# A change to a kernel

A Trainium2 kernel in Tile for eight cores. Each change is traced through the code before it is run; then its result is given, and at the end why.

## The inputs

From the reference program:

~~~python
D_MODEL = 2048
BATCH = 1
SEQ = 256
DEPTH = 1
A_HEADS = 16
A_HEAD_DIM = 128
A_PATTERNS = ((128, 1), (512, 4), (2048, 16))
A_BLOCK = 128
A_WIDTH = A_HEADS * A_HEAD_DIM
B_HEADS = 16
Q_LORA = 512
KV_LORA = 512
QK_NOPE = 128
QK_ROPE = 64
V_HEAD = 128
ROPE_THETA = 10000.0
Q_BLOCK = 128
N_KEYS = 128
N_EXPERTS = N_KEYS * N_KEYS
PEER_HEADS = 8
PEER_QDIM = 256
PEER_TOPK = 16
PEER_CHUNK = 128
LN_EPS = 1e-5
RMS_EPS = 1e-6
ALPHA = (2.0 * DEPTH) ** 0.25
BETA = (8.0 * DEPTH) ** -0.25
NEG = -1e30
IN_SIZES = (A_WIDTH, A_WIDTH, A_WIDTH, Q_LORA, KV_LORA, QK_ROPE, 2 * D_MODEL)
IN_WIDTH = sum(IN_SIZES)
IN_SPLITS = tuple(int(v) for v in np.cumsum(IN_SIZES)[:-1])
kernel_name = 'hybrid_dilated_mla_peer_deepnorm'
~~~

The reference program's inputs, by name, type and shape, before any split over the cores:

~~~text
x: bfloat16 [1, 256, 2048]
w_in: bfloat16 [1, 2048, 11328]
b_gates: bfloat16 [1, 4096]
a_w_out: bfloat16 [1, 2048, 2048]
mla_q_norm: bfloat16 [1, 512]
mla_w_uq: bfloat16 [1, 512, 3072]
mla_kv_norm: bfloat16 [1, 512]
mla_w_ukv: bfloat16 [1, 512, 4096]
mla_w_out: bfloat16 [1, 2048, 2048]
w_out: bfloat16 [1, 2048, 2048]
ln1_g: bfloat16 [1, 2048]
ln1_b: bfloat16 [1, 2048]
peer_w_query: bfloat16 [1, 2048, 2048]
peer_sub_keys_1: bfloat16 [1, 128, 128]
peer_sub_keys_2: bfloat16 [1, 128, 128]
peer_expert_down: bfloat16 [1, 16384, 2048]
peer_expert_up: bfloat16 [1, 16384, 2048]
ln2_g: bfloat16 [1, 2048]
ln2_b: bfloat16 [1, 2048]
~~~

## The kernel

This version passes the check below. Parts that the changes do not touch are left out, as marked.

~~~python
import math
import ml_dtypes
import numpy as np
import concourse.bass as bass
import concourse.tile as tile
from concourse import mybir
F32 = mybir.dt.float32
BF = mybir.dt.bfloat16
F16 = mybir.dt.float16
U16 = mybir.dt.uint16
ALU = mybir.AluOpType
AF = mybir.ActivationFunctionType
AX = mybir.AxisListType
GROUPS = [list(range(8))]
ALPHA = 2.0 ** 0.25
KB = 1024
_CORES = ("core_a", "core_b", "hbm")
def input_shard_spec():
    return {
        "a_w_out": (None, None, _CORES),
        "mla_w_uq": (None, None, _CORES),
        "mla_w_ukv": (None, None, _CORES),
        "mla_w_out": (None, None, _CORES),
        "w_out": (None, _CORES, None),
        "peer_w_query": (None, None, _CORES),
        "peer_expert_down": (None, _CORES, None),
        "peer_expert_up": (None, _CORES, None),
    }
# ... lines 29 to 57 left out
def kernel(tc: tile.TileContext, ins: dict, outs: list) -> None:
    nc = tc.nc
    v, sc, te, gp, sy = nc.vector, nc.scalar, nc.tensor, nc.gpsimd, nc.sync
# ... lines 61 to 69 left out
    ):
        def at(off, shape, dt, name):
            return ar.tile(shape, dt, name=name, offset=int(off))
        bump = {"p": 36 * KB}
        slots = {}
        def early(shape, dt, name):
            size = int(np.prod(shape[1:])) * mybir.dt.size(dt)
            size = -(-size // 32) * 32
            t = at(bump["p"], shape, dt, name)
            bump["p"] += size
            assert bump["p"] <= 64 * KB, name
            return t
        def early2(shape, dt, name):
            n, offs = slots.setdefault(name, [0, []])
            if n < 2:
                offs.append(bump["p"])
                t = early(shape, dt, f"{name}{n}")
            else:
                t = at(offs[n % 2], shape, dt, f"{name}{n}")
            slots[name][0] += 1
            return t
        def rsqrt(y, x, tmp):
            I32 = mybir.dt.int32
            v.tensor_scalar(tmp.bitcast(I32), x.bitcast(I32), 1, None, op0=ALU.logical_shift_right)
            v.tensor_scalar(y.bitcast(I32), tmp.bitcast(I32), -1.0, 1597463007.0, op0=ALU.mult, op1=ALU.add)
            for _ in range(3):
                v.scalar_tensor_tensor(tmp, y, -0.5, y, op0=ALU.mult, op1=ALU.mult)
                v.tensor_tensor(tmp, tmp, x, op=ALU.mult)
                v.scalar_tensor_tensor(y, tmp, 1.5, y, op0=ALU.add, op1=ALU.mult)
        def mm(name="mm"):
            return pmm.tile([128, 512], F32, name="mm")
        def lg():
            return plg.tile([128, 512], F32, name="lg")
        def xchg(out, in_, **word):
            with tc.collective(replica_groups=GROUPS, shared_outs=[out], sems=1) as cc:
                (s,) = cc.sems
                cc.remote_dma_broadcast_einops(out, in_, remote_sem=s, **word)
                cc.wait_inc(s, 16, acquire=[out])
        class Group:
            def __init__(self, outs):
                self.block = tc.collective(replica_groups=GROUPS, shared_outs=[t[:] for t in outs], sems=len(outs))
                self.cc = self.block.__enter__()
                self.sems = list(self.cc.sems)
            def send(self, out, in_, **word):
                s = self.sems.pop(0)
                self.cc.remote_dma_broadcast_einops(out, in_, remote_sem=s, **word)
                self.cc.wait_inc(s, 16, acquire=[out])
            def close(self):
                self.block.__exit__(None, None, None)
        def load_rows(t, src):
            src = src.rearrange("(k p) c -> p k c", p=128)
            return [lambda k=k: sy.dma_start(out=t[:, k : k + 2], in_=src[:, k : k + 2]) for k in range(0, 16, 2)]
# ... lines 122 to 125 left out
        identf = sm.tile([128, 128], F32, name="identf")
# ... lines 127 to 131 left out
        identb = sm.tile([128, 128], BF, name="identb")
        identh = sm.tile([128, 128], F16, name="identh")
        onesf = sm.tile([128, 128], F32, name="onesf")
        gp.memset(onesf[:], 1.0 / 2048)
        onesb = sm.tile([128, 2], BF, name="onesb")
        gp.memset(onesb[:], 1.0)
        cmask = sm.tile([128, 128], BF, name="cmask")
# ... lines 139 to 143 left out
        iota16 = sm.tile([128, 16], F16, name="iota16")
# ... lines 145 to 150 left out
        def load_win(t, col, eng=sy):
            src = w_in[:, col].rearrange("(a b j q) c -> a q j b c", a=4, b=8, q=2)
            for a in range(4):
                for q in range(2):
                    eng.dma_start(out=t[32 * a : 32 * a + 32, :, q, :], in_=src[a, q])
# ... lines 156 to 161 left out
        vrow = sm.tile([4, 128], BF, name="vrow")
        nrow = sm.tile([8, 128], BF, name="nrow")
# ... lines 164 to 167 left out
        lrow = sm.tile([32, 256], BF, name="lrow")
# ... lines 169 to 179 left out
        load_win(wv[:], bass.ds(pid * 256 + 4096, 256))
        ed = ins["peer_expert_down"][0].rearrange("(e c j) (a d) -> e a j c d", c=4, j=32, a=4)
        EdT, nats = {}, {}
        def load_ed(et):
            nat = at((152, 156, 184, 188, 152, 156, 184, 188, 96, 118, 122, 152, 156, 184, 188, 96)[et] * KB, [128, 4, 512], BF, f"nat{et}")
            for a in range(4):
                sy.dma_start(out=nat[32 * a : 32 * a + 32], in_=ed[et, a])
            nats[et] = nat
        abias = at(149 * KB, [128, 1536], BF, "abias")
        ab_d = nc.inline_tensor(_alibi_tables(), name="c_alibi")
        sy.dma_start(out=abias[:], in_=ab_d[:][bass.ds(pid, 1)].rearrange("o p f -> (o p) f"))
        uq = at(142 * KB, [128, 4, 384], BF, "uq")
        sy.dma_start(out=uq[:], in_=ins["mla_w_uq"][0].rearrange("(k p) c -> p k c", p=128))
        rope_d = nc.inline_tensor(_rope_table(), name="c_rope")
        rope = early([64, 576], F32, "rope")
        sy.dma_start(out=rope[:], in_=rope_d[:])
        ropec, ropes, swp = rope[:, 0:256], rope[:, 256:512], rope[:, 512:576]
        krows = sm.tile([128, 2, 128], BF, name="krows")
        for m in range(2):
            sy.dma_start(out=krows[:, m, :], in_=ins[f"peer_sub_keys_{m + 1}"][0])
        load_ed(0)
        ukv = at(145 * KB, [128, 4, 512], BF, "ukv")
        sy.dma_start(out=ukv[:], in_=ins["mla_w_ukv"][0].rearrange("(k p) c -> p k c", p=128))
        load_win(wg[0][:], bass.ds(pid * 256 + 7232, 256))
        load_ed(1)
        load_win(wg[1][:], bass.ds(pid * 256 + 7232 + 2048, 256))
        load_ed(2)
        load_ed(3)
        awo = at(64 * KB, [128, 16, 256], BF, "awo")
        mwo = at(72 * KB, [128, 16, 256], BF, "mwo")
        wout = at(80 * KB, [128, 2, 2048], BF, "wout")
        wq = at(88 * KB, [128, 8, 2, 256], BF, "wq")
        wq_s = ins["peer_w_query"][0].rearrange("(a b j q) c -> a j b (q c)", a=4, b=8, q=2)
        after = {
            3: load_rows(awo, ins["a_w_out"][0]),
            5: load_rows(mwo, ins["mla_w_out"][0]),
            6: [
                lambda k=k, q=q: sy.dma_start(
                    out=wout[:, k, q : q + 512], in_=ins["w_out"][0][128 * k : 128 * k + 128, q : q + 512]
                )
                for q in range(0, 2048, 512)
                for k in range(2)
            ],
            7: [
                lambda a=a, b=b: sy.dma_start(
                    out=wq[32 * a : 32 * a + 32, b : b + 4].rearrange("p b q c -> p b (q c)"), in_=wq_s[a][:, b : b + 4]
                )
                for a in range(4)
                for b in range(0, 8, 4)
            ],
        }
        for f in after[3]:
            f()
        chunks = {"n": 0, "limit": 9}
        def blocks(out, lo, src):
            v.transpose(
                out[:].rearrange("p b t q -> p b (t q)").bitcast(F32)[:, :, lo : lo + 32],
                src.bitcast(F32).rearrange("p (b j) -> p b j", j=32),
            )
        def tr_to(n):
            tr(max(0, n - chunks["n"]))
        def tr(n):
            for _ in range(n):
                et, c = divmod(chunks["n"], 4)
                if et >= chunks["limit"]:
                    return
                if c == 0:
                    EdT[et] = at(4 * et * KB, [128, 8, 128, 2], BF, f"EdT{et}")
                blocks(EdT[et], 32 * c, nats[et][:, c, :])
                chunks["n"] += 1
                if c == 3 and et < 4:
                    load_ed(et + 4)
                    for f in after.get(et + 4, ()):
                        f()
                    if et == 3:
                        for n in range(8, 11):
                            load_ed(n)
                elif c == 3 and et < 9:
                    load_ed(et + 7)
        xT = at(160 * KB, [128, 8, 256, 2], BF, "xT")
        for c in range(8):
            blocks(xT, 32 * c, xn[:, c, :])
        v.tensor_copy(identb[:], identf[:])
        vecs = sm.tile([128, 76], F32, name="vecs")
        pst = ptp.tile([128, 1024], BF, name="tp")
        te.transpose(pst[:, 0:8], nrow[:], identb[0:8, 0:8])
        v.tensor_copy(vecs[:, 68:76], pst[:, 0:8])
        gown = sm.tile([128, 1], F32, name="gown")
        v.tensor_copy(gown[:], vecs[:, bass.ds(pidv + 68, 1)])
        bgh = sm.tile([128, 4], F32, name="bgh")
        TILES = [(b, q) for b in range(8) for q in range(2)]
        def proj(out, w, lo, width):
            for n, (b, q) in enumerate(TILES):
                te.matmul(out, w[:, b, q, lo : lo + width], xT[:, b, :, q], start=n == 0, stop=n == 15)
        csend = early([128, 130], F32, "csend")
        ps = mm()
# ... lines 276 to 283 left out
        for hh in range(2):
# ... lines 285 to 287 left out
            if hh == 1:
# ... lines 289 to 296 left out
                sel16f = sm.tile([128, 16], F32, name="sel16f")
# ... lines 298 to 300 left out
                sel16 = sm.tile([128, 16], F16, name="sel16")
                v.tensor_copy(sel16[:], sel16f[:])
                tpv = ptp.tile([128, 1024], BF, name="tp")
                te.transpose(tpv[:, 64:68], vrow[:], identb[0:4, 0:4])
                for q in range(2):
                    te.transpose(tpv[:, 32 * q : 32 * q + 32], lrow[:, q::2], identb[0:32, 0:32])
                v.tensor_scalar(bgh[:], tpv[:, 64:68], 0.5, None, op0=ALU.mult)
                v.tensor_copy(
                    vecs[:, 0:64].rearrange("p (n b q) -> p q n b", n=4, q=2),
                    tpv[:, 0:64].rearrange("p (q n b) -> p q n b", q=2, n=4),
                )
                xown = sm.tile([128, 16, 32], F32, name="xown")
                for it in range(2):
                    for q in range(2):
                        v.tensor_scalar(
                            xown[:].rearrange("p (b q) (i t) -> p q i b t", q=2, i=2)[:, q, it],
                            xT[:, :, bass.ds(pidv * 16 + 128 * it, 16), q], ALPHA, None, op0=ALU.mult,
                        )
        for hh in range(2):
            ps = mm()
            proj(ps[:, 0:256], wqk[1], 128 * hh, 128)
            sc.copy(kT[:, hh, :], ps[:, 0:256])
        for t in range(2):
            ps = mm()
            for n, (b, q) in enumerate(TILES):
                te.matmul(
                    ps[:, 0:256], xT[:, b, 128 * t : 128 * t + 128, q], wv[:, b, q, :], start=n == 0, stop=n == 15
                )
            sc.copy(vA[:, t, :], ps[:, 0:256])
        crec = [crecv[:, r, 0:128].bitcast(F16) for r in range(8)]
        ab = abias[:].rearrange("p (s h c) -> p s h c", s=2, h=2)
        asend = sm.tile([128, 2, 256], F16, name="asend")
        bsend = [sm.tile([128, 2, 128], F16, name=f"bsend{it}") for it in range(2)]
        qn = early([128, 2, 256], F16, "qn")
        kn = early([128, 2, 256], F16, "kn")
        qr = early([64, 2, 256], F16, "qr")
        krr = early([64, 256], F16, "krr")
        vB = early([128, 2, 256], F16, "vB")
        rms = early([128, 2, 2], F32, "rms")
        rsc = early([128, 2], F32, "rsc")
        units = [(br, hh, it) for br in "AB" for it in range(2) for hh in range(2)]
        state = {}
        def step1(u):
            br, hh, it = units[u]
            L = 128 * (it + 1)
            tk = slice(128 * it, 128 * it + 128)
            ps = lg()
            m = wk.tile([128, 4], F32, name="sm_m")
            if br == "A":
                lo = 0 if it == 0 else 128
                te.matmul(ps[:, 0:L], qT[:, hh, tk], kT[:, hh, 0:L], start=True, stop=False)
                te.matmul(ps[:, 0:L], identb[:], ab[:, 0, hh, lo : lo + L], start=False, stop=False)
                te.matmul(ps[:, 0:L], identb[:], ab[:, 1, hh, lo : lo + L], start=False, stop=True)
                scale = 1.0
            else:
                te.matmul(ps[:, 0:L], qn[:, hh, tk], kn[:, hh, 0:L], start=True, stop=False)
                te.matmul(ps[:, 0:L], qr[:, hh, tk], krr[:, 0:L], start=False, stop=False)
                te.matmul(ps[:, L - 128 : L], identb[:], cmask[:], start=False, stop=True)
                scale = rsc[:, it : it + 1]
            v.reduce_max(m[:, 0:1], ps[:, 0:L], axis=AX.X)
            v.tensor_scalar(m[:, 1:2], m[:, 0:1], scale, -1.0, op0=ALU.mult, op1=ALU.mult)
            e = early2([128, 256], F32, "sm_e")
            sc.activation(e[:, 0:L], ps[:, 0:L], AF.Exp, bias=m[:, 1:2], scale=scale, accum_out=m[:, 2:3])
            state[u] = [m, e]
        def step2(u):
            br, hh, it = units[u]
            L = 128 * (it + 1)
            m, e = state[u]
            v.reciprocal(m[:, 3:4], m[:, 2:3])
            p = early2([128, 256], F16, "sm_p")
            v.tensor_scalar(p[:, 0:L], e[:, 0:L], m[:, 3:4], None, op0=ALU.mult)
            state[u] = p
        def step3(u):
            br, hh, it = units[u]
            L = 128 * (it + 1)
            p = state[u]
            tp = ptp.tile([128, 1024], F16, name="tp")
            for jt in range(it + 1):
                te.transpose(tp[:, 128 * jt : 128 * jt + 128], p[:, 128 * jt : 128 * jt + 128], identh[:])
            pt = early2([128, 256], F16, "sm_pt")
            sc.copy(pt[:, 0:L], tp[:, 0:L])
            state[u] = pt
        def step4(u):
            br, hh, it = units[u]
            pt = state[u]
            vt = vA if br == "A" else vB
            out = asend[:, hh, 128 * it : 128 * it + 128] if br == "A" else bsend[it][:, hh, :]
            ps = mm()
            for jt in range(it + 1):
                te.matmul(
                    ps[:, 0:128], vt[:, jt, 128 * hh : 128 * hh + 128], pt[:, 128 * jt : 128 * jt + 128],
                    start=jt == 0, stop=jt == it,
                )
            v.tensor_copy(out, ps[:, 0:128])
# ... lines 395 to 397 left out
        rkb = early([128, 256], F32, "rkb")
        def rope_apply(out, src, w, tmp):
            n = w // 256
            ps = mm()
            te.matmul(ps[0:64, 0:w], swp, src, start=True, stop=True)
            def rest():
                v.tensor_tensor(
                    tmp.rearrange("p (n t) -> p n t", n=n), ps[0:64, 0:w].rearrange("p (n t) -> p n t", n=n),
                    ropes.unsqueeze(1).to_broadcast([64, n, 256]), op=ALU.mult,
                )
                v.tensor_tensor(
                    src.rearrange("p (n t) -> p n t", n=n), src.rearrange("p (n t) -> p n t", n=n),
                    ropec.unsqueeze(1).to_broadcast([64, n, 256]), op=ALU.mult,
                )
                v.tensor_tensor(out, src, tmp, op=ALU.add)
            later.append(rest)
        def f_kr():
            ps = mm()
            proj(ps[0:64, 0:256], wkr, 0, 64)
            sc.copy(krf[:], ps[0:64, 0:256])
        diag = early([128, 256], F32, "diag")
        def f_rms():
            ss = early([128, 2, 2], F32, "ss")
            v.tensor_reduce(
                ss[:], crecv[:, :, 128:130].rearrange("p (g r) t -> p g t r", g=2), axis=AX.X, op=ALU.add,
            )
            rmt = early([128, 2, 2], F32, "rmt")
            v.tensor_scalar(ss[:], ss[:], 1.0 / 512, 1e-6, op0=ALU.mult, op1=ALU.add)
            flat = lambda t: t[:].rearrange("p a b -> p (a b)")
            rsqrt(flat(rms), flat(ss), flat(rmt))
            v.tensor_scalar(rsc[:], rms[:, 0, :], 192.0 ** -0.5, None, op0=ALU.mult)
            for t in range(2):
                v.tensor_scalar(
                    diag[:, 128 * t : 128 * t + 128], identf[:], rms[:, 1, t : t + 1], 2048.0,
                    op0=ALU.mult, op1=ALU.mult,
                )
        def f_qr():
            ps = mm()
            for hh in range(2):
                for k in range(4):
                    te.matmul(
                        ps[0:64, 256 * hh : 256 * hh + 256], uq[:, k, 192 * hh + 128 : 192 * hh + 192],
                        crec[k], start=k == 0, stop=k == 3,
                    )
            sc.copy(qrf[:], ps[0:64, :])
        def f_rkb():
            ps = mm()
            te.matmul(ps[:, 0:256], onesf[:], diag[:], start=True, stop=True)
            sc.copy(rkb[:], ps[:, 0:256])
        def f_qn(hh):
            ps = mm()
            for k in range(4):
                te.matmul(ps[:, 0:256], uq[:, k, 192 * hh : 192 * hh + 128], crec[k], start=k == 0, stop=k == 3)
            sc.copy(qn[:, hh, :], ps[:, 0:256])
        def f_kn(hh):
            ps = mm()
            for k in range(4):
                te.matmul(ps[:, 0:256], ukv[:, k, 256 * hh : 256 * hh + 128], crec[4 + k], start=k == 0, stop=k == 3)
            later.append(lambda: v.tensor_tensor(kn[:, hh, :], ps[:, 0:256], rkb[:], op=ALU.mult))
        ukv_v = ukv[:].rearrange("p k (h c) -> p k h c", h=2)
        def f_v(t):
            ps = mm()
            for k in range(4):
                te.matmul(
                    ps[:, 0:256].rearrange("p (h c) -> p h c", h=2), crec[4 + k][:, 128 * t : 128 * t + 128],
                    ukv_v[:, k, :, 128:256], start=k == 0, stop=k == 3,
                )
            sc.activation(vB[:, t, :], ps[:, 0:256], AF.Copy, scale=rms[:, 1, t : t + 1])
        gates = sm.tile([128, 4, 256], F16, name="gates")
        later = []
        def f_gate(n):
            hf, m = divmod(n, 2)
            ps = mm()
            proj(ps[:, 0:256], wg[hf], 128 * m, 128)
            th = early2([128, 256], F32, "th")
            sc.activation(th[:], ps[:, 0:256], AF.Tanh, bias=bgh[:, n : n + 1], scale=0.5)
            later.append(lambda: v.tensor_scalar(gates[:, n, :], th[:], 0.5, 0.5, op0=ALU.mult, op1=ALU.add))
        def f_rope():
            rope_apply(qr[:].rearrange("p h t -> p (h t)"), qrf[:], 512, rt1[:])
            rope_apply(krr[:], krf[:], 256, rt1[:, 0:256])
        wo_out = []
        def f_ya(m):
            if m == 0:
                wo_out.append(mm())
            ps = wo_out[0]
            for k in range(16):
                te.matmul(
                    ps[:, 256 * m : 256 * m + 256], awo[:, k, 128 * m : 128 * m + 128],
                    arecv[:, k // 2, 256 * (k % 2) : 256 * (k % 2) + 256], start=k == 0, stop=k == 15,
                )
        fill = [
            [f_kr], [f_qr, f_rkb, lambda: f_qn(0), lambda: f_qn(1), f_rope],
            [lambda: f_kn(0), lambda: f_kn(1), lambda: f_v(0)], [lambda: f_v(1), lambda: f_gate(0)],
            [lambda: f_gate(1)], [lambda: f_gate(2)], [lambda: f_gate(3)], [], [lambda: f_ya(0)], [],
        ]
        arecv = at(168 * KB, [128, 8, 512], F16, "arecv")
        brecv = [at((176 + 4 * it) * KB, [128, 8, 2, 128], F16, f"brecv{it}") for it in range(2)]
        mr = [at((102 + 4 * it) * KB, [128, 2048], F16, f"mr{it}") for it in range(2)]
        hT = [at((110 + 4 * it) * KB, [128, 8, 16, 16], F16, f"hT{it}") for it in range(2)]
        rrecv = [sm.tile([128, 48], F16, name=f"rrecv{it}") for it in range(2)]
        group = Group([arecv, *brecv, *mr, *hT, rrecv[0]])
        def send_b(it):
            group.send(
                brecv[it][:].rearrange("p r h t -> p r (h t)"), bsend[it][:].rearrange("p h t -> p (h t)"),
                repeat="R p f -> S p R f",
            )
        f_rms()
        for u in range(10):
            if 1 <= u <= 8:
                step2(u - 1)
            if u < 8:
                step1(u)
            now, later[:] = list(later), []
            if u in (5, 7, 8, 9):
                step4(u - 2)
            if u == 5:
                group.send(arecv[:], asend[:].rearrange("p h t -> p (h t)"), repeat="R p f -> S p R f")
            if u == 7:
                send_b(0)
            if u < 9:
                for f in fill[u]:
                    f()
            tr((0, 0, 1, 2, 2, 2, 2, 1, 0, 0)[u])
            for f in now:
                f()
            if 2 <= u < 7 and u != 5:
                step4(u - 2)
            if 1 <= u <= 8:
                step3(u - 1)
            tr((0, 2, 1, 2, 2, 2, 2, 1, 0, 0)[u])
        send_b(1)
        def small(off, shape, dt, name):
            return at(off * KB, shape, dt, name)
        warm = sm.tile([128, 1], F32, name="warm")
        sc.activation(warm[:], onesf[:, 0:1], AF.Sqrt)
        f_ya(1)
        KT = sm.tile([128, 2, 128], BF, name="KT")
        tp = ptp.tile([128, 1024], BF, name="tp")
        for m in range(2):
            te.transpose(tp[:, 128 * m : 128 * m + 128], krows[:, m, :], identb[:])
        v.tensor_copy(KT[:].rearrange("p m k -> p (m k)"), tp[:, 0:256])
        iot = at(140 * KB, [128, 128, 16], F16, "iot")
        gp.iota(iot[:], pattern=[[1, 128], [0, 16]], base=0, channel_multiplier=0, allow_small_or_imprecise_dtypes=True)
        gv = gates[:].rearrange("p (h m) t -> p h m t", h=2)
        ps = wo_out[0]
        tA = small(128, [128, 2, 256], F32, "tA")
        v.tensor_tensor(tA[:], ps[:].rearrange("p (m t) -> p m t", m=2), gv[:, 0], op=ALU.mult)
        chunks["limit"] = 16
        tr_to(24)
        tT = small(132, [128, 2, 256], F16, "tT")
        yb = [mm(), mm()]
        def f_yb(it, m):
            for k in range(16):
                te.matmul(
                    yb[it][:, 128 * m : 128 * m + 128], mwo[:, k, 128 * m : 128 * m + 128],
                    brecv[it][:, k // 2, k % 2, :],
                    start=k == 0, stop=k == 15,
                )
        for it in range(2):
            f_yb(it, 0)
            f_yb(it, 1)
            tk = slice(128 * it, 128 * it + 128)
            tB = small(130 + it, [128, 2, 128], F32, f"tB{it}")
            v.tensor_tensor(tB[:], yb[it][:, 0:256].rearrange("p (m t) -> p m t", m=2), gv[:, 1, :, tk], op=ALU.mult)
            v.tensor_tensor(tT[:, :, tk], tA[:, :, tk], tB[:], op=ALU.add)
            ms = small(144 + 4 * it, [128, 8, 2, 4, 32], F16, f"ms{it}")
            for a in range(4):
                ps = mm()
                for k in range(2):
                    te.matmul(ps[:], tT[:, k, tk], wout[:, k, 512 * a : 512 * a + 512], start=k == 0, stop=k == 1)
                src = ps[:].rearrange("p (b j q) -> p b q j", j=32, q=2)
                if it == 1 or a % 2 == 0:
                    sc.copy(ms[:, :, :, a, :], src)
                else:
                    v.tensor_copy(ms[:, :, :, a, :], src)
            group.send(mr[it][:], ms[:].rearrange("p b q a j -> p (b q a j)"), rearrange="R (S t) f -> S (R t) f")
            tr_to(28 + 4 * it)
        def norm_sums(r, r2off, svoff, name):
            r2 = small(r2off, [128, 16, 16], F32, f"r2_{name}")
            sv = small(svoff, [128, 32], F32, f"sv_{name}")
            sc.activation(r2[:], r[:], AF.Square)
            v.tensor_reduce(sv[:, 0:16], r[:].rearrange("p b t -> p t b"), axis=AX.X, op=ALU.add)
            v.tensor_reduce(sv[:, 16:32], r2[:].rearrange("p b t -> p t b"), axis=AX.X, op=ALU.add)
            return r2, sv
        def norm_apply(r, r2, svs, mvoff, n, name, last):
            mv = small(mvoff, [128, 4, 16], F32, f"mv_{name}")
            ps = lg()
            for k, sv in enumerate(svs):
                te.matmul(ps[:, 0:32], onesf[:], sv, start=k == 0, stop=k == len(svs) - 1)
            v.tensor_copy(mv[:, 0, :], ps[:, 0:16])
            v.tensor_tensor(mv[:, 2, :], mv[:, 0, :], mv[:, 0, :], op=ALU.mult)
            v.scalar_tensor_tensor(mv[:, 2, :], ps[:, 16:32], 1e-5, mv[:, 2, :], op0=ALU.add, op1=ALU.subtract)
            sc.activation(mv[:, 3, :], mv[:, 2, :], AF.Sqrt)
            g = vecs[:, 32 * n : 32 * n + 16].unsqueeze(2).to_broadcast([128, 16, 16])
            bvec = vecs[:, 32 * n + 16 : 32 * n + 32].unsqueeze(2).to_broadcast([128, 16, 16])
            v.tensor_tensor(r[:], r[:], mv[:, 0:1, :].to_broadcast([128, 16, 16]), op=ALU.subtract)
            v.tensor_tensor(r2[:], r[:], g, op=ALU.mult)
            v.reciprocal(mv[:, 3, :], mv[:, 3, :])
            v.tensor_tensor(r2[:], r2[:], mv[:, 3:4, :].to_broadcast([128, 16, 16]), op=ALU.mult)
            last(r2, bvec)
        h32 = sm.tile([128, 2, 16, 16], F32, name="h32")
        xown_v = xown[:].rearrange("p b (i t) -> p b i t", i=2)
        r2s = []
        for it in range(2):
            ps = lg()
            for b in range(16):
                te.matmul(
                    ps[:, 16 * b : 16 * b + 16], mr[it][:, 128 * b : 128 * b + 128], sel16[:], start=True, stop=True
                )
            rowt = small(133 + it, [128, 16, 16], F32, f"rowt{it}")
            v.tensor_tensor(
                rowt[:], ps[:, 0:256].rearrange("p (b t) -> p b t", b=16), xown_v[:, :, it, :], op=ALU.add,
            )
            hs = small(139 + 0.5 * it, [128, 16, 16], F16, f"hs{it}")
            r2, sv = norm_sums(rowt, 135 + it, 137 + it, f"a{it}")
            def ln1_last(tmp, bvec, hs=hs):
                v.tensor_tensor(hs[:], tmp[:], bvec, op=ALU.add)
            norm_apply(rowt, r2, [sv[:]], 137.25 + it, 0, f"a{it}", ln1_last)
            group.send(
                hT[it][:].rearrange("p r b t -> p r (b t)"), hs[:].rearrange("p b t -> p (b t)"), repeat="R p f -> S p R f"
            )
            r2s.append(r2)
        tr_to(44)
        for it in range(2):
            v.tensor_tensor(
                h32[:, it], r2s[it][:], vecs[:, 16:32].unsqueeze(2).to_broadcast([128, 16, 16]), op=ALU.add
            )
        def query(it):
            base = 128 + 6 * it
            qs = small(base, [128, 2, 128], F16, f"qs{it}")
            ps = mm()
            for m in range(2):
                for n, (b, q) in enumerate(TILES):
                    te.matmul(
                        ps[:, 128 * m : 128 * m + 128].rearrange("p (r t) -> p r t", r=8),
                        wq[:, b, q, 128 * m : 128 * m + 128], hT[it][:, :, n, :], start=n == 0, stop=n == 15,
                    )
            sc.copy(qs[:].rearrange("p m t -> p (m t)"), ps[:, 0:256])
            return qs
        def scores(it, qs):
            base = 128 + 6 * it
            ps = lg()
            for m in range(2):
                te.matmul(ps[:, 128 * m : 128 * m + 128], qs[:, m, :], KT[:, m, :], start=True, stop=True)
            S0 = small(base + 1, [128, 2, 128], F32, f"S0{it}")
            sc.copy(S0[:].rearrange("p n k -> p (n k)"), ps[:, 0:256])
            S1 = small(base + 2, [128, 2, 128], F32, f"S1{it}")
            top = sm.tile([128, 2, 16], F32, name=f"top{it}")
            tix = sm.tile([128, 2, 16], U16, name=f"tix{it}")
            for n in range(2):
                v.max(top[:, n, 0:8], S0[:, n, :])
                v.max_index(tix[:, n, 0:8], top[:, n, 0:8], S0[:, n, :])
                tr(1)
                v.match_replace(out=S1[:, n, :], in_to_replace=top[:, n, 0:8], in_values=S0[:, n, :], imm_value=-3.0e38)
                tr(1)
                v.max(top[:, n, 8:16], S1[:, n, :])
                tr(1)
                v.max_index(tix[:, n, 8:16], top[:, n, 8:16], S1[:, n, :])
            tixf = sm.tile([128, 2, 16], F16, name=f"tixf{it}")
            v.tensor_copy(tixf[:], tix[:])
            C0 = small(base + 3, [128, 16, 16], F32, f"C0{it}")
            v.tensor_tensor(
                C0[:], top[:, 0, :].unsqueeze(2).to_broadcast([128, 16, 16]),
                top[:, 1, :].unsqueeze(1).to_broadcast([128, 16, 16]), op=ALU.add,
            )
            C1 = small(base + 4, [128, 256], F32, f"C1{it}")
            ts = sm.tile([128, 16], F32, name=f"ts{it}")
            pos = sm.tile([128, 16], U16, name=f"pos{it}")
            cf = C0[:].rearrange("p a b -> p (a b)")
            tr(2)
            v.max(ts[:, 0:8], cf)
            tr(1)
            v.max_index(pos[:, 0:8], ts[:, 0:8], cf)
            v.match_replace(out=C1[:], in_to_replace=ts[:, 0:8], in_values=cf, imm_value=-3.0e38)
            tr(1)
            v.max(ts[:, 8:16], C1[:])
            tr(1)
            v.max_index(pos[:, 8:16], ts[:, 8:16], C1[:])
            return tixf, ts, pos
        def decode(it, tixf, ts, pos):
            base = 128 + 6 * it
            rinfo = sm.tile([128, 3, 16], F16, name=f"rinfo{it}")
            gz = sm.tile([128, 4], F32, name=f"gz{it}")
            ge = sm.tile([128, 16], F32, name=f"ge{it}")
            v.tensor_scalar(gz[:, 0:1], ts[:, 0:1], -1.0, None, op0=ALU.mult)
            sc.activation(ge[:], ts[:], AF.Exp, bias=gz[:, 0:1], accum_out=gz[:, 1:2])
            pu = sm.tile([128, 2, 16], U16, name=f"pu{it}")
            pf = sm.tile([128, 2, 16], F16, name=f"pf{it}")
            v.tensor_scalar(pu[:, 0], pos[:], 4, None, op0=ALU.logical_shift_right)
            v.tensor_scalar(pu[:, 1], pos[:], 15, None, op0=ALU.bitwise_and)
            v.tensor_copy(pf[:], pu[:])
            eq = small(base + 5, [128, 2, 16, 16], F16, f"eq{it}")
            v.tensor_tensor(
                eq[:], pf[:].unsqueeze(3).to_broadcast([128, 2, 16, 16]),
                iota16[:].unsqueeze(1).unsqueeze(1).to_broadcast([128, 2, 16, 16]), op=ALU.is_equal,
            )
            v.tensor_tensor(eq[:], eq[:], tixf[:].unsqueeze(2).to_broadcast([128, 2, 16, 16]), op=ALU.mult)
            with nc.allow_low_precision("one-hot pick of an integer below 128"):
                v.tensor_reduce(rinfo[:, 0:2, :], eq[:], axis=AX.X, op=ALU.add)
            v.reciprocal(gz[:, 2:3], gz[:, 1:2])
            v.tensor_scalar(rinfo[:, 2, :], ge[:], gz[:, 2:3], None, op0=ALU.mult)
            return rinfo
        def route(it, rinfo):
            rsend = sm.tile([16, 8, 48], F16, name=f"rsend{it}")
            tp = ptp.tile([128, 1024], F16, name="tp")
            for q in range(3):
                te.transpose(tp[0:16, 128 * q : 128 * q + 128], rinfo[:, q, :], identh[:])
            v.tensor_copy(
                rsend[:].rearrange("k s (q t) -> k s q t", q=3),
                tp[0:16, 0:384].rearrange("k (q s t) -> k s q t", q=3, s=8),
            )
            (xchg if it else group.send)(rrecv[it][:], rsend[:], rearrange="R p S f -> S (R p) f")
            if it == 0:
                group.close()
            return rrecv[it]
        def onehots(it, rrecv):
            oh2 = small(144, [128, 128, 16], F16, f"oh2{it}")
            oh1 = small(148, [128, 128, 16], F16, f"oh1{it}")
            def rb(q):
                return rrecv[:, 16 * q : 16 * q + 16].unsqueeze(1).to_broadcast([128, 128, 16])
            v.tensor_tensor(oh2[:], rb(1), iot[:], op=ALU.is_equal)
            v.tensor_tensor(oh1[:], rb(0), iot[:], op=ALU.is_equal)
            v.tensor_tensor(oh1[:], oh1[:], rb(2), op=ALU.mult)
            return oh2, oh1
        def gate_matrix(it, oh2, oh1):
# ... lines 723 to 734 left out
            G = Gs[it]
# ... lines 736 to 741 left out
        AT = [small(160 + 4 * it, [128, 16, 8, 16], F16, f"AT{it}") for it in range(2)]
        Eu = {}
        ETS = [*range(8, 14), 14, 15, 1, 2, 0, 3, 4, 5, 6, 7]
        def load_up(lo, hi):
            for et in ETS[lo:hi]:
                off = (96, 100, 104, 118, 122, 152, 156, 0)[et] if et < 8 else 64 + 4 * (et - 8)
                Eu[et] = at(off * KB, [128, 2048], BF, f"Eu{et}")
                for q in range(0, 2048, 1024):
                    sy.dma_start(
                        out=Eu[et][:, q : q + 1024],
                        in_=ins["peer_expert_up"][0][128 * et : 128 * et + 128, q : q + 1024],
                    )
        def down(it, g, after={}):
            ps = mm()
            for et in range(4 * g, 4 * g + 4):
                o = ps[:, 128 * (et % 4) : 128 * (et % 4) + 128].rearrange("p (r t) -> p r t", r=8)
                for n, (b, q) in enumerate(TILES):
                    te.matmul(o, EdT[et][:, b, :, q], hT[it][:, :, n, :], start=n == 0, stop=n == 15)
                after.get(et - 4 * g, lambda: None)()
            sc.activation(AT[it][:, 4 * g : 4 * g + 4].rearrange("p e r t -> p (e r t)"), ps[:], AF.Gelu)
        def weigh(it, G):
            Gv = G[:].rearrange("p r i t -> p i r t")
            for q in range(4):
                d = AT[it][:, 4 * q : 4 * q + 4]
                v.tensor_tensor(d, d, Gv[:, 4 * q : 4 * q + 4], op=ALU.mult)
        def up(it, c, ys, n0):
            ps = mm()
            for et in ETS:
                te.matmul(
                    ps[:].rearrange("p (a f) -> p a f", a=4), AT[it][:, et].rearrange("p r t -> p (r t)"),
                    Eu[et][:].rearrange("p (a c f) -> p c a f", a=4, c=4)[:, c], start=et == ETS[0], stop=et == ETS[-1],
                )
            dst = ys[:, n0 : n0 + 4].rearrange("p (b q) a j -> p q a b j", q=2)
            src = ps[:].rearrange("p (a b j q) -> p q a b j", a=4, b=2, q=2)
            sc.copy(dst[:, 0], src[:, 0])
            v.tensor_copy(dst[:, 1], src[:, 1])
        def send(it, c, n, ys):
            yr = yrs[it, c]
            last.send(yr[:], ys[:].rearrange("p n a j -> p (n a j)"), rearrange="R (S t) f -> S (R t) f")
            return yr
        def gather(it, c, n, yr, rfin, r2, sv):
            ps = lg()
            w = 4 * n
# ... lines 785 to 797 left out
        out_v = outs[0][0].rearrange("(i r t) (a f) -> i a t r f", i=2, r=8, a=8)
        def ln2(it, rfin, r2, svs):
            base = 128 + 4 * it
            oT = small(base + 3, [128, 4, 2, 16, 2], BF, f"oT{it}")
            def last(tmp, bvec):
                for q in range(2):
                    v.tensor_tensor(
                        oT[:].rearrange("p c s t q -> p q s c t")[:, q],
                        tmp[:].rearrange("p (s c q) t -> p q s c t", s=2, q=2)[:, q],
                        bvec.rearrange("p (s c q) t -> p q s c t", s=2, q=2)[:, q], op=ALU.add,
                    )
            norm_apply(rfin, r2, svs, base + 2.5, 1, f"b{it}", last)
            oN = small(base + 3.5, [128, 256], BF, f"oN{it}")
            v.transpose(oN[:].bitcast(F32), oT[:].rearrange("p c s t q -> p (c s t q)").bitcast(F32))
            return oN
        def finish(it, oN):
            orc = orcs[it]
            last.send(orc[:], oN[:], repeat="R p f -> S p R f")
            for a in range(8):
                (sy if it == 0 else (sy, sc, sy, sc, sy, sc, gp, gp)[a]).dma_start(out=out_v[it, a], in_=orc[16 * a : 16 * a + 16])
        send_G = {0: xchg}
        load_up(0, 6)
        qs0 = query(0)
        got = {}
        down(0, 0, {0: lambda: got.update(a=scores(0, qs0))})
        qs1 = query(1)
        load_up(6, 10)
        down(0, 1, {0: lambda: got.update(i=decode(0, *got["a"]))})
        tr(64)
        load_up(10, 16)
        down(0, 2, {1: lambda: got.update(r=route(0, got["i"])), 2: lambda: got.update(a=scores(1, qs1))})
        down(0, 3)
        oh = onehots(0, got["r"])
        down(1, 0)
        ri1 = decode(1, *got["a"])
        down(1, 1, {3: lambda: got.update(g=gate_matrix(0, *oh))})
        G0 = got["g"]
        down(1, 2, {1: lambda: got.update(r=route(1, ri1))})
        weigh(0, G0)
        oh = onehots(1, got["r"])
        down(1, 3)
        yrs = {
            (i, c): small(off, [128, 512 * n], F16, f"yr{i}{c}")
            for i, c, n, off in ((0, 0, 4, 4), (1, 0, 2, 8), (1, 2, 1, 10), (1, 3, 1, 11))
        }
        orcs = [small(12 + 4 * it, [128, 8, 256], BF, f"orc{it}") for it in range(2)]
        last = Group([Gs[1], yrs[0, 0], yrs[1, 0], yrs[1, 2], orcs[0], yrs[1, 3], orcs[1]])
        send_G[1] = last.send
        sc.activation(warm[:], onesf[:, 0:1], AF.Sqrt)
        ys = small(168, [128, 16, 4, 32], F16, "ys0")
        for c in range(4):
# ... lines 849 to 855 left out
        r2 = [small(129 + 4 * it, [128, 16, 16], F32, f"r2_b{it}") for it in range(2)]
        sv = [small(130 + 4 * it, [128, 4, 32], F32, f"sv_b{it}") for it in range(2)]
# ... lines 858 to 878 left out
~~~

## The check

Each version is built for the chip and then run in the instruction-level simulator with its race detector on. The run must end, and the outputs must be finite and agree with the reference within bounds. A version can fail by a data race, a semaphore race, a deadlock, NaN or inf, wrong values, a read of memory that it has not written, or a refusal by the build. The simulator fills memory that was never written with NaN and refuses most reads of bytes that still belong to an earlier tile. Tile gives a tile its slot at its first write; tiles of one tag take their slots in the order in which the code first writes them, while other ready work may be reordered; a deadlock over slots is found when the kernel is built.

## Change 1, to the kernel above

~~~diff
--- before.py
+++ after.py
@@ -203,24 +203,21 @@
         load_win(wg[0][:], bass.ds(pid * 256 + 7232, 256))
         load_ed(1)
         load_win(wg[1][:], bass.ds(pid * 256 + 7232 + 2048, 256))
-        load_ed(2)
-        load_ed(3)
         awo = at(64 * KB, [128, 16, 256], BF, "awo")
         mwo = at(72 * KB, [128, 16, 256], BF, "mwo")
         wout = at(80 * KB, [128, 2, 2048], BF, "wout")
         wq = at(88 * KB, [128, 8, 2, 256], BF, "wq")
         wq_s = ins["peer_w_query"][0].rearrange("(a b j q) c -> a j b (q c)", a=4, b=8, q=2)
+        first = load_rows(awo, ins["a_w_out"][0]) + load_rows(mwo, ins["mla_w_out"][0])
         after = {
-            3: load_rows(awo, ins["a_w_out"][0]),
-            5: load_rows(mwo, ins["mla_w_out"][0]),
-            6: [
+            3: [
                 lambda k=k, q=q: sy.dma_start(
                     out=wout[:, k, q : q + 512], in_=ins["w_out"][0][128 * k : 128 * k + 128, q : q + 512]
                 )
                 for q in range(0, 2048, 512)
                 for k in range(2)
             ],
-            7: [
+            5: [
                 lambda a=a, b=b: sy.dma_start(
                     out=wq[32 * a : 32 * a + 32, b : b + 4].rearrange("p b q c -> p b (q c)"), in_=wq_s[a][:, b : b + 4]
                 )
@@ -228,8 +225,12 @@
                 for b in range(0, 8, 4)
             ],
         }
+        for f in first:
+            f()
+        load_ed(2)
         for f in after[3]:
             f()
+        load_ed(3)
         chunks = {"n": 0, "limit": 9}
         def blocks(out, lo, src):
             v.transpose(
@@ -329,7 +330,7 @@
             sc.copy(vA[:, t, :], ps[:, 0:256])
         crec = [crecv[:, r, 0:128].bitcast(F16) for r in range(8)]
         ab = abias[:].rearrange("p (s h c) -> p s h c", s=2, h=2)
-        asend = sm.tile([128, 2, 256], F16, name="asend")
+        asend = [sm.tile([128, 2, 128], F16, name=f"asend{it}") for it in range(2)]
         bsend = [sm.tile([128, 2, 128], F16, name=f"bsend{it}") for it in range(2)]
         qn = early([128, 2, 256], F16, "qn")
         kn = early([128, 2, 256], F16, "kn")
@@ -338,7 +339,7 @@
         vB = early([128, 2, 256], F16, "vB")
         rms = early([128, 2, 2], F32, "rms")
         rsc = early([128, 2], F32, "rsc")
-        units = [(br, hh, it) for br in "AB" for it in range(2) for hh in range(2)]
+        units = [(br, hh, it) for it in range(2) for br in "AB" for hh in range(2)]
         state = {}
         def step1(u):
             br, hh, it = units[u]
@@ -384,7 +385,7 @@
             br, hh, it = units[u]
             pt = state[u]
             vt = vA if br == "A" else vB
-            out = asend[:, hh, 128 * it : 128 * it + 128] if br == "A" else bsend[it][:, hh, :]
+            out = (asend if br == "A" else bsend)[it][:, hh, :]
             ps = mm()
             for jt in range(it + 1):
                 te.matmul(
@@ -475,32 +476,79 @@
         def f_rope():
             rope_apply(qr[:].rearrange("p h t -> p (h t)"), qrf[:], 512, rt1[:])
             rope_apply(krr[:], krf[:], 256, rt1[:, 0:256])
-        wo_out = []
-        def f_ya(m):
-            if m == 0:
-                wo_out.append(mm())
-            ps = wo_out[0]
-            for k in range(16):
-                te.matmul(
-                    ps[:, 256 * m : 256 * m + 256], awo[:, k, 128 * m : 128 * m + 128],
-                    arecv[:, k // 2, 256 * (k % 2) : 256 * (k % 2) + 256], start=k == 0, stop=k == 15,
-                )
+        gv = gates[:].rearrange("p (h m) t -> p h m t", h=2)
+        tA, yb = {}, {}
+        def small(off, shape, dt, name):
+            return at(off * KB, shape, dt, name)
+        def f_ya(it):
+            ps = mm()
+            for m in range(2):
+                for k in range(16):
+                    te.matmul(
+                        ps[:, 128 * m : 128 * m + 128], awo[:, k, 128 * m : 128 * m + 128],
+                        arecv[it][:, k // 2, k % 2, :], start=k == 0, stop=k == 15,
+                    )
+            tA[it] = small(128 + it, [128, 2, 128], F32, f"tA{it}")
+            v.tensor_tensor(
+                tA[it][:], ps[:, 0:256].rearrange("p (m t) -> p m t", m=2), gv[:, 0, :, 128 * it : 128 * it + 128],
+                op=ALU.mult,
+            )
+        def f_yb(it, ms):
+            if it not in yb:
+                yb[it] = mm()
+            for m in ms:
+                for k in range(16):
+                    te.matmul(
+                        yb[it][:, 128 * m : 128 * m + 128], mwo[:, k, 128 * m : 128 * m + 128],
+                        brecv[it][:, k // 2, k % 2, :], start=k == 0, stop=k == 15,
+                    )
+        def f_t(it):
+            tk = slice(128 * it, 128 * it + 128)
+            tB = small(130 + it, [128, 2, 128], F32, f"tB{it}")
+            v.tensor_tensor(tB[:], yb[it][:, 0:256].rearrange("p (m t) -> p m t", m=2), gv[:, 1, :, tk], op=ALU.mult)
+            tT = small(132 + 0.5 * it, [128, 2, 128], F16, f"tT{it}")
+            v.tensor_tensor(tT[:], tA[it][:], tB[:], op=ALU.add)
+            yb[it] = tT
+        def f_mix(it):
+            tT = yb[it]
+            ms = small(144 + 4 * it, [128, 8, 2, 4, 32], F16, f"ms{it}")
+            for a in range(4):
+                ps = mm()
+                for k in range(2):
+                    te.matmul(ps[:], tT[:, k, :], wout[:, k, 512 * a : 512 * a + 512], start=k == 0, stop=k == 1)
+                src = ps[:].rearrange("p (b j q) -> p b q j", j=32, q=2)
+                if it == 1 or a % 2 == 0:
+                    sc.copy(ms[:, :, :, a, :], src)
+                else:
+                    v.tensor_copy(ms[:, :, :, a, :], src)
+            group.send(mr[it][:], ms[:].rearrange("p b q a j -> p (b q a j)"), rearrange="R (S t) f -> S (R t) f")
+        def flush():
+            for f in later:
+                f()
+            later.clear()
         fill = [
-            [f_kr], [f_qr, f_rkb, lambda: f_qn(0), lambda: f_qn(1), f_rope],
-            [lambda: f_kn(0), lambda: f_kn(1), lambda: f_v(0)], [lambda: f_v(1), lambda: f_gate(0)],
-            [lambda: f_gate(1)], [lambda: f_gate(2)], [lambda: f_gate(3)], [], [lambda: f_ya(0)], [],
+            [f_kr, f_qr, f_rkb, f_rope, flush, lambda: f_qn(0), lambda: f_qn(1), lambda: f_kn(0), lambda: f_kn(1), flush],
+            [lambda: f_v(0)], [lambda: f_v(1), lambda: f_gate(0)],
+            [lambda: f_gate(1)], [lambda: f_gate(2)], [lambda: f_gate(3)], [lambda: f_ya(0)],
+            [lambda: f_yb(0, (0, 1)), lambda: f_t(0)], [lambda: f_mix(0)], [],
         ]
-        arecv = at(168 * KB, [128, 8, 512], F16, "arecv")
+        arecv = [at((168 + 4 * it) * KB, [128, 8, 2, 128], F16, f"arecv{it}") for it in range(2)]
         brecv = [at((176 + 4 * it) * KB, [128, 8, 2, 128], F16, f"brecv{it}") for it in range(2)]
         mr = [at((102 + 4 * it) * KB, [128, 2048], F16, f"mr{it}") for it in range(2)]
         hT = [at((110 + 4 * it) * KB, [128, 8, 16, 16], F16, f"hT{it}") for it in range(2)]
         rrecv = [sm.tile([128, 48], F16, name=f"rrecv{it}") for it in range(2)]
-        group = Group([arecv, *brecv, *mr, *hT, rrecv[0]])
-        def send_b(it):
+        group = Group([*arecv, *brecv, *mr, *hT, rrecv[0]])
+        def send_y(recv, mine):
             group.send(
-                brecv[it][:].rearrange("p r h t -> p r (h t)"), bsend[it][:].rearrange("p h t -> p (h t)"),
+                recv[:].rearrange("p r h t -> p r (h t)"), mine[:].rearrange("p h t -> p (h t)"),
                 repeat="R p f -> S p R f",
             )
+        KT = sm.tile([128, 2, 128], BF, name="KT")
+        tp = ptp.tile([128, 1024], BF, name="tp")
+        for m in range(2):
+            te.transpose(tp[:, 128 * m : 128 * m + 128], krows[:, m, :], identb[:])
+        v.tensor_copy(KT[:].rearrange("p m k -> p (m k)"), tp[:, 0:256])
+        sends = {3: (arecv[0], asend[0]), 5: (brecv[0], bsend[0]), 7: (arecv[1], asend[1]), 9: (brecv[1], bsend[1])}
         f_rms()
         for u in range(10):
             if 1 <= u <= 8:
@@ -508,70 +556,27 @@
             if u < 8:
                 step1(u)
             now, later[:] = list(later), []
-            if u in (5, 7, 8, 9):
+            if u in (3, 5, 7, 8, 9):
                 step4(u - 2)
-            if u == 5:
-                group.send(arecv[:], asend[:].rearrange("p h t -> p (h t)"), repeat="R p f -> S p R f")
-            if u == 7:
-                send_b(0)
-            if u < 9:
-                for f in fill[u]:
-                    f()
-            tr((0, 0, 1, 2, 2, 2, 2, 1, 0, 0)[u])
+            if u in sends:
+                send_y(*sends[u])
+            for f in fill[u]:
+                f()
+            tr((0, 0, 1, 2, 2, 2, 1, 1, 0, 0)[u])
             for f in now:
                 f()
-            if 2 <= u < 7 and u != 5:
+            if u in (2, 4, 6):
                 step4(u - 2)
             if 1 <= u <= 8:
                 step3(u - 1)
-            tr((0, 2, 1, 2, 2, 2, 2, 1, 0, 0)[u])
-        send_b(1)
-        def small(off, shape, dt, name):
-            return at(off * KB, shape, dt, name)
+            tr((0, 0, 1, 2, 2, 2, 1, 1, 0, 0)[u])
         warm = sm.tile([128, 1], F32, name="warm")
         sc.activation(warm[:], onesf[:, 0:1], AF.Sqrt)
         f_ya(1)
-        KT = sm.tile([128, 2, 128], BF, name="KT")
-        tp = ptp.tile([128, 1024], BF, name="tp")
-        for m in range(2):
-            te.transpose(tp[:, 128 * m : 128 * m + 128], krows[:, m, :], identb[:])
-        v.tensor_copy(KT[:].rearrange("p m k -> p (m k)"), tp[:, 0:256])
         iot = at(140 * KB, [128, 128, 16], F16, "iot")
         gp.iota(iot[:], pattern=[[1, 128], [0, 16]], base=0, channel_multiplier=0, allow_small_or_imprecise_dtypes=True)
-        gv = gates[:].rearrange("p (h m) t -> p h m t", h=2)
-        ps = wo_out[0]
-        tA = small(128, [128, 2, 256], F32, "tA")
-        v.tensor_tensor(tA[:], ps[:].rearrange("p (m t) -> p m t", m=2), gv[:, 0], op=ALU.mult)
         chunks["limit"] = 16
-        tr_to(24)
-        tT = small(132, [128, 2, 256], F16, "tT")
-        yb = [mm(), mm()]
-        def f_yb(it, m):
-            for k in range(16):
-                te.matmul(
-                    yb[it][:, 128 * m : 128 * m + 128], mwo[:, k, 128 * m : 128 * m + 128],
-                    brecv[it][:, k // 2, k % 2, :],
-                    start=k == 0, stop=k == 15,
-                )
-        for it in range(2):
-            f_yb(it, 0)
-            f_yb(it, 1)
-            tk = slice(128 * it, 128 * it + 128)
-            tB = small(130 + it, [128, 2, 128], F32, f"tB{it}")
-            v.tensor_tensor(tB[:], yb[it][:, 0:256].rearrange("p (m t) -> p m t", m=2), gv[:, 1, :, tk], op=ALU.mult)
-            v.tensor_tensor(tT[:, :, tk], tA[:, :, tk], tB[:], op=ALU.add)
-            ms = small(144 + 4 * it, [128, 8, 2, 4, 32], F16, f"ms{it}")
-            for a in range(4):
-                ps = mm()
-                for k in range(2):
-                    te.matmul(ps[:], tT[:, k, tk], wout[:, k, 512 * a : 512 * a + 512], start=k == 0, stop=k == 1)
-                src = ps[:].rearrange("p (b j q) -> p b q j", j=32, q=2)
-                if it == 1 or a % 2 == 0:
-                    sc.copy(ms[:, :, :, a, :], src)
-                else:
-                    v.tensor_copy(ms[:, :, :, a, :], src)
-            group.send(mr[it][:], ms[:].rearrange("p b q a j -> p (b q a j)"), rearrange="R (S t) f -> S (R t) f")
-            tr_to(28 + 4 * it)
+        tr_to(20)
         def norm_sums(r, r2off, svoff, name):
             r2 = small(r2off, [128, 16, 16], F32, f"r2_{name}")
             sv = small(svoff, [128, 32], F32, f"sv_{name}")
@@ -597,8 +602,8 @@
             last(r2, bvec)
         h32 = sm.tile([128, 2, 16, 16], F32, name="h32")
         xown_v = xown[:].rearrange("p b (i t) -> p b i t", i=2)
-        r2s = []
-        for it in range(2):
+        ln1 = {}
+        def ln1_gather(it):
             ps = lg()
             for b in range(16):
                 te.matmul(
@@ -608,20 +613,28 @@
             v.tensor_tensor(
                 rowt[:], ps[:, 0:256].rearrange("p (b t) -> p b t", b=16), xown_v[:, :, it, :], op=ALU.add,
             )
+            ln1[it] = (rowt, *norm_sums(rowt, 135 + it, 137 + it, f"a{it}"))
+        def ln1_apply(it):
+            rowt, r2, sv = ln1[it]
             hs = small(139 + 0.5 * it, [128, 16, 16], F16, f"hs{it}")
-            r2, sv = norm_sums(rowt, 135 + it, 137 + it, f"a{it}")
-            def ln1_last(tmp, bvec, hs=hs):
+            def ln1_last(tmp, bvec):
                 v.tensor_tensor(hs[:], tmp[:], bvec, op=ALU.add)
             norm_apply(rowt, r2, [sv[:]], 137.25 + it, 0, f"a{it}", ln1_last)
             group.send(
-                hT[it][:].rearrange("p r b t -> p r (b t)"), hs[:].rearrange("p b t -> p (b t)"), repeat="R p f -> S p R f"
-            )
-            r2s.append(r2)
-        tr_to(44)
-        for it in range(2):
+                hT[it][:].rearrange("p r b t -> p r (b t)"), hs[:].rearrange("p b t -> p (b t)"),
+                repeat="R p f -> S p R f",
+            )
+        def keep_h(it):
             v.tensor_tensor(
-                h32[:, it], r2s[it][:], vecs[:, 16:32].unsqueeze(2).to_broadcast([128, 16, 16]), op=ALU.add
-            )
+                h32[:, it], ln1[it][1][:], vecs[:, 16:32].unsqueeze(2).to_broadcast([128, 16, 16]), op=ALU.add
+            )
+        ln1_gather(0)
+        f_yb(1, (0,))
+        ln1_apply(0)
+        f_yb(1, (1,))
+        f_t(1)
+        f_mix(1)
+        tr_to(26)
         def query(it):
             base = 128 + 6 * it
             qs = small(base, [128, 2, 128], F16, f"qs{it}")
@@ -819,13 +832,21 @@
         load_up(0, 6)
         qs0 = query(0)
         got = {}
-        down(0, 0, {0: lambda: got.update(a=scores(0, qs0))})
+        ln1_gather(1)
+        tr_to(28)
+        def second():
+            ln1_apply(1)
+            tr_to(32)
+            got.update(a=scores(0, qs0))
+        down(0, 0, {1: second})
+        down(0, 1, {2: lambda: got.update(i=decode(0, *got["a"]))})
         qs1 = query(1)
         load_up(6, 10)
-        down(0, 1, {0: lambda: got.update(i=decode(0, *got["a"]))})
+        for it in range(2):
+            keep_h(it)
         tr(64)
         load_up(10, 16)
-        down(0, 2, {1: lambda: got.update(r=route(0, got["i"])), 2: lambda: got.update(a=scores(1, qs1))})
+        down(0, 2, {0: lambda: got.update(r=route(0, got["i"])), 1: lambda: got.update(a=scores(1, qs1))})
         down(0, 3)
         oh = onehots(0, got["r"])
         down(1, 0)
~~~

### Trace

1. Hunks in order.
 - Loads: `awo`, `mwo` and `wout` (64 to 88 KB) are queued around `load_ed(2)` and `load_ed(3)`. `wq` moves from key 7 to key 5.
 - `asend` becomes two tiles of 512 bytes. `units` becomes it-major. `step4` picks `asend[it]`.
 - `f_ya`, `f_yb`, `f_t` and `f_mix` are per token half, using tag `mm` and offsets 128 to 133 and 144 to 152 KB. `flush` and a new `fill` appear.
 - `arecv` is split at 168 and 172 KB. The group has nine semaphores. `KT` moves ahead of the loop. `sends` and the `tr` counts are new.
 - LN1 splits into `ln1_gather`, `ln1_apply` and `keep_h`.
 - The tail reorders `query`, `scores`, `decode` and `down`.

2. Loads. `tr` calls `after.get(et + 4, ())` with et 0 to 3, so keys 4 to 7. Key 3 is run only by `for f in after[3]`, and key 5 runs when et = 1 ends. Every weight is therefore loaded once. `wq` is traced at chunk 8. The new counts give 2 chunks by u=2, 6 by u=3 and 8 after the first `tr` of u=4. Could 88 to 96 KB still hold a gate weight? In the old order `wq` was written at chunk 16, in u=5, while `f_gate(3)` ran in u=6, so `wg[1]` cannot be there without the passing kernel having a cycle. `wg[0]` serves gates 0 and 1, now at u=2 and u=3, before u=4. Whether anything lies at 72 to 88 KB earlier is in lines left out. A DMA waiting there for an older reader holds back later SP transfers, but nothing printed makes such a reader need `nat2` or `nat3`.

3. Unit order. `units` is A0, A1, B0, B1 for it=0, then the same for it=1. B is first scored by `step1(2)` at u=2. Are `qn`, `kn`, `qr`, `krr` and `rsc` written by then? `f_rms` runs before the loop and writes `rsc`. `fill[0]` runs `f_kr, f_qr, f_rkb, f_rope, flush`, then both `f_qn`, both `f_kn` and `flush`. The first flush runs the two rope rests in order, sharing `rt1` as before; the second multiplies `kn` by `rkb`, which `f_rkb` has written. `step4(2)` at u=4 reads `vB[:, 0]` from u=1; it=1 reads `vB[:, 1]` from u=2. All writers precede.

4. `step4` coverage. Early list (3, 5, 7, 8, 9) gives units 1, 3, 5, 6, 7; `if u in (2, 4, 6)` gives 0, 2, 4. Each occurs once, after its `step3` in the preceding trip. Sends: at u=3 `asend[0]` has units 0 and 1; at u=5 `bsend[0]` has 2 and 3; at u=7 `asend[1]` has 4 and 5; at u=9 `bsend[1]` has 6 and 7. All four are whole.

5. `fill` has 1 + 2 + 4 + 3 = 10 entries, matching `fill[u]` for u up to 9. `f_ya(0)` at u=6 reads gates 0 and 1. Their final multiplies are in `now` at u=3 and u=4. `f_t(0)` at u=7 reads gates 2 and 3, finished in `now` at u=5 and u=6. For half 1 everything is earlier. The question of an unwritten gate closes.

6. Semaphores. `Group([*arecv, *brecv, *mr, *hT, rrecv[0]])` makes 2+2+2+2+1 = 9. Sends are arecv0, brecv0, arecv1, mr0, brecv1, hT0, mr1, hT1, rrecv0: nine pops. Does the send order need to match the list? `send` pops any semaphore and passes the same one with `acquire=[out]`, so each semaphore has one transfer and one wait of 16. `group.close()` follows the ninth in `route(0)`. All cores trace the same order; each receive is read only after its send: arecv0 at u=6, brecv0 at u=7, mr0 in `ln1_gather(0)`, brecv1 in `f_yb(1, ...)`. No cross-core cycle appears.

7. Receive bytes. arecv0 at 168 to 172 KB is now filled from u=3 instead of u=5. The last `crec` reads are `f_v(1)` at u=2; `qrf`, `krf` and `rt1` finish at u=0. Even if the group's readiness covers all its buffers, the gate reads end at u=5, before the first receive is consumed at u=6, so PE is not held ahead of them.

8. A-side tensors live longer: `kT`, `qT` and `abias` to u=5, `vA` to u=7. `abias` is at 149 to 152 KB; `ms0` takes 144 to 148 at u=8, and `ms1` 148 to 152 after the loop. Chunk 16 ends in u=6 and loads nats at 96, 118 and 122 KB, before the `vA` read of u=7. Where `vA` lies is in lines left out, so this cannot be settled from print; `EdT` does not take `early` space in the loop, since `limit` 9 keeps `EdT` below 36 KB.

9. PSUM slots. Within `fill[0]` two rope tiles, then two `kn` tiles, are outstanding at most, each pair drained by `flush`. `yb[1]` spans `ln1_apply(0)`, which takes only `lg`. `down(0,0)` holds one `mm` while `second` uses `lg` only. For `f_yb(1, (1,))`, its start clears bits in the bank, yet the finished columns 0 to 127 keep their data, as the Trainium skill's PSUM page says.

10. Small offsets. `tA` 128 to 130, `tB` 130 to 132, `tT0` 132 to 132.5 and `tT1` 132.5 to 133. `query(0)` and `scores(0)` take 128 to 133 after `f_mix(1)`. The delayed `keep_h` reads `r2` at 135 and 136. Does `query(1)`, traced before it, overwrite them? `qs1` is 134 to 134.5, over `rowt1`, whose last read is `ln1_apply(1)` in `second`. `S0` and `S1` of it=1 do take 135 and 136, but `scores(1)` is traced inside `down(0, 2)`, after `keep_h`. `decode(0)` takes 133, over the dead `rowt0`. `h32` then gets the normalized `r2`, as before.

11. Experts. `load_up(0, 6)` overwrites 64 to 88 KB after `f_mix(1)`. `load_up(6, 10)` writes 88 to 96 after `query(1)`, and 100 to 108 over `mr`, after `ln1_gather(1)`. `down(0, 1)` needs `EdT` 4 to 7: `second` does `tr_to(32)`, which completes them. `EdT` 9 onward begins at chunk 36, when `early` tiles are dead. `tr(64)` precedes `down(0, 2)`.

12. Data flow of the tail. `decode(0)` uses `got["a"]` from `second`; `route(0)` then uses `got["i"]`; `scores(1)` replaces `a` afterwards. `query(1)` follows the hT1 send. `KT` is written from `krows` before `scores`, and its operands match the moved lines. New matmuls mix bf16 weights with fp16 receives exactly as `f_yb` already did.

13. Weighing. No fault is certain or found in printed lines. The riskiest new access is the late `r2` read in `keep_h`; it closes because `scores(1)` is traced only in `down(0, 2, {... 1: ...})`. The residual risk is the placement of left-out tiles (`vA`, early weights), which would show as a slot deadlock. The forecast is that the version passes.

Verdict before the run: it passes the check (chance of passing: 77 in 100).

### Result

The version passed the check.

## Why change 1 passed

A near version read memory that it had not written, or went out of bounds:

~~~text
concourse.bass_interp.WorkerFailure: Worker process crashed during simulation: 1 (exit code 1), 2 (exit code 1), 3 (exit code 1), 4 (exit code 1), 5 (exit code 1), 6 (exit code 1), 7 (exit code 1), 8 (exit code 1)
Worker 1 raised RuntimeError: Attempt to read data for sbuf tensor qr_455 (id: 56) accessed memory that's uninitialized
(The other workers' errors are in this exception's `raised`, and on stderr.)
~~~

From that version to this one:

~~~diff
--- before.py
+++ after.py
@@ -523,7 +523,11 @@
                     v.tensor_copy(ms[:, :, :, a, :], src)
             group.send(mr[it][:], ms[:].rearrange("p b q a j -> p (b q a j)"), rearrange="R (S t) f -> S (R t) f")
+        def flush():
+            for f in later:
+                f()
+            later.clear()
         fill = [
-            [f_kr, f_qr, f_rkb, lambda: f_qn(0), lambda: f_qn(1), lambda: f_kn(0), lambda: f_kn(1)],
-            [f_rope, lambda: f_v(0)], [lambda: f_v(1), lambda: f_gate(0)],
+            [f_kr, f_qr, f_rkb, f_rope, flush, lambda: f_qn(0), lambda: f_qn(1), lambda: f_kn(0), lambda: f_kn(1), flush],
+            [lambda: f_v(0)], [lambda: f_v(1), lambda: f_gate(0)],
             [lambda: f_gate(1)], [lambda: f_gate(2)], [lambda: f_gate(3)], [lambda: f_ya(0)],
             [lambda: f_yb(0, (0, 1)), lambda: f_t(0)], [lambda: f_mix(0)], [],
~~~

It holds because the rope results are finished before the first B unit is scored. With `units` running A0, A1, B0, B1 for it=0, `step1(2)` at u=2 reads `qn`, `kn`, `qr`, `krr` and `rsc`. `rope_apply` issues the swap matmul at once but puts the three vector operations, the last of which writes `qr` or `krr`, into `later`. The loop drains `later` one trip late: `now, later[:] = list(later), []` comes after `step1(u)`, and `now` runs after `fill[u]`.

In the near version `f_rope` stood in `fill[1]`, so its deferred writes ran in `now` at u=2, behind `step1(2)` of that trip. That order made the first read of `qr` precede its first write, as the message says: `sbuf tensor qr_455 ... accessed memory that's uninitialized`. Here `f_rope, flush` stand in `fill[0]`, so both writes are traced at u=0. `kn` was safe either way: from `fill[0]` its multiply would run in `now` at u=1.

In the kernel before the change B began at u=4, which protected the same deferral. The refusal of the unwritten read comes from the message; the order comes from the code.

The trace in hindsight. The forecast was right. One inference in step 2 is false: that `wg[1]` at 88 to 96 KB would have given the passing kernel a cycle. That kernel traces `load_up(10, 16)`, which writes `Eu[7]` at 0 KB, before `down(1, 0)` reads `EdT[0]` in the same bytes, and it passes, so a write may be traced ahead of the last reader of its bytes and wait for it. A late `f_gate(3)` would only hold the `wq` load, and nothing printed makes that gate need a transfer queued behind it, so the conclusion that the move is safe stands. The conclusions of the other steps hold. Step 3 decided it: it asked whether `qn`, `kn`, `qr`, `krr` and `rsc` are written before `step1(2)` and closed the question with the two flushes in `fill[0]`, which is the point where the near version broke. Step 13 ranks the late `r2` read in `keep_h` as the riskiest access instead; the near run points at the rope writes.

Steps 2, 7 and 8 rested partly on left-out placements (gate weights, `crecv`, `vA`), and step 9 on an unprinted PSUM slot count. The pass settles the doubt about a slot deadlock found at the build. It settles nothing about timing on a chip, which was not run.

To carry over. When work units are reordered so that a consumer comes earlier, follow each write deferred through a list such as `later` to the trip in which it is actually issued, and compare that with the consumer's place within the same trip.
